# Splitting half of the down-projection weights with an accumulating DMA, with buffer counts rebalanced between the block pool and the weight pool

A Trainium2 kernel in Tile, reviewed for correctness before it was run.

## The reference

~~~python
import jax, jax.numpy as jnp
from jax import lax
import numpy as np
D_MODEL = 2048
BATCH = 1
SEQ = 256
DEPTH = 1
HEAD_DIM = 128
N_HEADS_DIL = 8
N_HEADS_SB = 8
DIL_PATTERNS = ((128, 1), (512, 4), (2048, 16))
BLOCK = 128
ROT_DIM = HEAD_DIM // 4
ROPE_THETA = 500000.0
D_FF = 4 * D_MODEL
PLE_DIM = 256
EPS = 1e-6
W_DIL = N_HEADS_DIL * HEAD_DIM
W_SB = N_HEADS_SB * HEAD_DIM
D_IN = 3 * W_DIL + 3 * W_SB + 2 * D_MODEL
kernel_name = "hybrid_dilated_stickbreaking_gated_block"
def rmsnorm(x, g):
    xf = x.astype(jnp.float32)
    y = xf * lax.rsqrt(jnp.mean(xf * xf, axis=-1, keepdims=True) + EPS)
    return (y * g.astype(jnp.float32)).astype(x.dtype)
def partial_rope(x, pos):
    half = ROT_DIM // 2
    inv = ROPE_THETA ** (-jnp.arange(0, ROT_DIM, 2, dtype=jnp.float32) / ROT_DIM)
    ang = pos[:, None] * inv[None, :]
    cos = jnp.cos(ang)[None, :, None, :]
    sin = jnp.sin(ang)[None, :, None, :]
    xr = x[..., :ROT_DIM].astype(jnp.float32)
    x1, x2 = xr[..., :half], xr[..., half:]
    rot = jnp.concatenate([x1 * cos - x2 * sin, x2 * cos + x1 * sin], axis=-1)
    return jnp.concatenate([rot.astype(x.dtype), x[..., ROT_DIM:]], axis=-1)
def dilated_window(q, k, v, window, dilation):
    B, S, H, Dh = q.shape
    W = window // dilation
    assert W <= BLOCK
    M = S // dilation
    Mp = -(-M // BLOCK) * BLOCK
    nb = Mp // BLOCK
    def to_blocks(t):
        t = t.astype(jnp.float32).reshape(B, M, dilation, H, Dh).transpose(0, 2, 3, 1, 4)
        t = jnp.pad(t, ((0, 0), (0, 0), (0, 0), (0, Mp - M), (0, 0)))
        return t.reshape(B, dilation, H, nb, BLOCK, Dh)
    qb, kb, vb = to_blocks(q), to_blocks(k), to_blocks(v)
    def with_prev(t):
        prev = jnp.pad(t, ((0, 0), (0, 0), (0, 0), (1, 0), (0, 0), (0, 0)))[:, :, :, :-1]
        return jnp.concatenate([prev, t], axis=-2)
    kw, vw = with_prev(kb), with_prev(vb)
    s = jnp.einsum('bdhnqe,bdhnke->bdhnqk', qb, kw) * (HEAD_DIM ** -0.5)
    n_i = jnp.arange(nb)[:, None, None]
    q_i = jnp.arange(BLOCK)[None, :, None]
    k_i = jnp.arange(2 * BLOCK)[None, None, :]
    dist = BLOCK + q_i - k_i
    valid = (dist >= 0) & (dist <= W) & ((n_i > 0) | (k_i >= BLOCK))
    s = jnp.where(valid, s, -jnp.inf)
    m = jnp.max(s, axis=-1, keepdims=True)
    e = jnp.exp(s - m)
    den = jnp.sum(e, axis=-1, keepdims=True)
    o = jnp.einsum('bdhnqk,bdhnke->bdhnqe', e, vw) / den
    lse = (m + jnp.log(den))[..., 0]
    o = o.reshape(B, dilation, H, Mp, Dh)[:, :, :, :M].transpose(0, 3, 1, 2, 4).reshape(B, S, H, Dh)
    lse = lse.reshape(B, dilation, H, Mp)[:, :, :, :M].transpose(0, 3, 1, 2).reshape(B, S, H)
    return o, lse
def dilated_mixture(q, k, v):
    outs, lses = [], []
    for window, dilation in DIL_PATTERNS:
        o, l = dilated_window(q, k, v, window, dilation)
        outs.append(o)
        lses.append(l)
    o = jnp.stack(outs, axis=0)
    w = jax.nn.softmax(jnp.stack(lses, axis=0), axis=0)
    return jnp.sum(w[..., None] * o, axis=0)
def stick_breaking(q, k, v):
    B, S, H, Dh = q.shape
    nq = S // BLOCK
    qf = q.astype(jnp.float32).transpose(0, 2, 1, 3)
    kf = k.astype(jnp.float32).transpose(0, 2, 1, 3)
    vf = v.astype(jnp.float32).transpose(0, 2, 1, 3)
    qblocks = qf.reshape(B, H, nq, BLOCK, Dh).transpose(2, 0, 1, 3, 4)
    key_pos = jnp.arange(S)
    def one_block(args):
        qb, n = args
        z = jnp.einsum('bhqe,bhke->bhqk', qb, kf) * (HEAD_DIM ** -0.5)
        q_pos = n * BLOCK + jnp.arange(BLOCK)
        causal = key_pos[None, :] < q_pos[:, None]
        log_1mb = jnp.where(causal, jax.nn.log_sigmoid(-z), 0.0)
        after = lax.cumsum(log_1mb, axis=3, reverse=True) - log_1mb
        a = jnp.where(causal, jnp.exp(jax.nn.log_sigmoid(z) + after), 0.0)
        return jnp.einsum('bhqk,bhke->bhqe', a, vf)
    o = lax.map(one_block, (qblocks, jnp.arange(nq)))
    return o.transpose(1, 0, 3, 2, 4).reshape(B, S, H, Dh)
def setup_inputs(seed: int = 0) -> dict:
    key = jax.random.key(seed)
    ks = jax.random.split(key, 16)
    def w(k, shape, fan_in):
        return jax.random.normal(k, shape, jnp.float32) * (fan_in ** -0.5)
    def gain(k, shape):
        return 1.0 + 0.05 * jax.random.normal(k, shape, jnp.float32)
    return {
        "x": jax.random.normal(ks[0], (BATCH, SEQ, D_MODEL), jnp.float32),
        "p": jax.random.normal(ks[1], (DEPTH, BATCH, SEQ, PLE_DIM), jnp.float32),
        "g_mix": gain(ks[2], (DEPTH, D_MODEL)),
        "w_in": w(ks[3], (DEPTH, D_MODEL, D_IN), D_MODEL),
        "qn_gain": gain(ks[4], (DEPTH, HEAD_DIM)),
        "kn_gain": gain(ks[5], (DEPTH, HEAD_DIM)),
        "w_branch_a": w(ks[6], (DEPTH, W_DIL, D_MODEL), W_DIL),
        "w_branch_b": w(ks[7], (DEPTH, W_SB, D_MODEL), W_SB),
        "w_out": w(ks[8], (DEPTH, D_MODEL, D_MODEL), D_MODEL),
        "g_mlp": gain(ks[9], (DEPTH, D_MODEL)),
        "w_up": w(ks[10], (DEPTH, D_MODEL, D_FF), D_MODEL),
        "w_down": w(ks[11], (DEPTH, D_FF, D_MODEL), D_FF),
        "g_ple": gain(ks[12], (DEPTH, D_MODEL)),
        "w_ple_gate": w(ks[13], (DEPTH, D_MODEL, D_MODEL), D_MODEL),
        "w_ple_proj": w(ks[14], (DEPTH, PLE_DIM, D_MODEL), PLE_DIM),
    }
def reference(x, p, g_mix, w_in, qn_gain, kn_gain, w_branch_a, w_branch_b, w_out,
              g_mlp, w_up, w_down, g_ple, w_ple_gate, w_ple_proj):
    B, S, _ = x.shape
    pos = jnp.arange(S, dtype=jnp.float32)
    splits = np.cumsum([W_DIL, W_DIL, W_DIL, W_SB, W_SB, W_SB, D_MODEL])
    for i in range(DEPTH):
        h = rmsnorm(x, g_mix[i])
        proj = h @ w_in[i]
        qa, ka, va, qb, kb, vb, ga, gb = jnp.split(proj, splits, axis=-1)
        qa = qa.reshape(B, S, N_HEADS_DIL, HEAD_DIM)
        ka = ka.reshape(B, S, N_HEADS_DIL, HEAD_DIM)
        va = va.reshape(B, S, N_HEADS_DIL, HEAD_DIM)
        qa = partial_rope(rmsnorm(qa, qn_gain[i]), pos)
        ka = partial_rope(rmsnorm(ka, kn_gain[i]), pos)
        ya = dilated_mixture(qa, ka, va).astype(x.dtype).reshape(B, S, W_DIL)
        qb = qb.reshape(B, S, N_HEADS_SB, HEAD_DIM)
        kb = kb.reshape(B, S, N_HEADS_SB, HEAD_DIM)
        vb = vb.reshape(B, S, N_HEADS_SB, HEAD_DIM)
        yb = stick_breaking(qb, kb, vb).astype(x.dtype).reshape(B, S, W_SB)
        merged = jax.nn.sigmoid(ga) * (ya @ w_branch_a[i]) + jax.nn.sigmoid(gb) * (yb @ w_branch_b[i])
        x = x + merged @ w_out[i]
        hm = rmsnorm(x, g_mlp[i])
        x = x + jnp.square(jax.nn.relu(hm @ w_up[i])) @ w_down[i]
        hp = rmsnorm(x, g_ple[i])
        x = x + (p[i] @ w_ple_proj[i]) * jax.nn.sigmoid(hp @ w_ple_gate[i])
    return x
_drawn_inputs = setup_inputs
def setup_inputs(seed=0):
    import zlib
    import numpy as np
    out = dict(_drawn_inputs(seed))
    spreads = {}
    factors = {'qn_gain': 8.0, 'kn_gain': 8.0, 'g_ple': 24.015}
    for name, (base, spread) in spreads.items():
        noise = np.random.default_rng([zlib.crc32(name.encode()), seed]).standard_normal(out[name].shape)
        drawn = base * np.exp(spread * noise) if base else spread * noise
        out[name] = __import__('jax').numpy.asarray(drawn.astype(out[name].dtype))
    for name, factor in factors.items():
        out[name] = (out[name] * factor).astype(out[name].dtype)
    return out
~~~

## The kernel before

This version passed the check below.

~~~python
import math
from contextlib import ExitStack
import numpy as np
import concourse.bass as bass
import concourse.tile as tile
from concourse import mybir
from concourse._compat import with_exitstack
F32 = mybir.dt.float32
F32R = mybir.dt.float32r
AF = mybir.ActivationFunctionType
ALU = mybir.AluOpType
AX = mybir.AxisListType
PSUM = bass.MemoryType.PSUM
P = 128
T = 256
D = 2048
DT = D // P
DFF = 8192
NH = 8
DH = 128
ROT = 32
HALF = ROT // 2
EPS = 1e-6
SCALE = DH ** -0.5
NEG = -1e30
PATTERNS = ((128, 1), (512, 4), (2048, 16))
C_ID, C_ONES, C_TRI, C_LOGC, C_SBM, C_COS, C_SIN = 0, 128, 256, 384, 768, 1152, 1184
C_END = 1216
WARM = 1
def shape_constants():
    c = np.zeros((P, C_END), np.float32)
    c[:, C_ID:C_ID + P] = np.eye(P)
    c[:, C_ONES:C_ONES + P] = 1.0
    i = np.arange(P)
    c[:, C_TRI:C_TRI + P] = i[:, None] >= i[None, :]
    t, s = np.arange(T)[:, None], np.arange(T)[None, :]
    count = np.zeros((T, T), np.int64)
    for window, dil in PATTERNS:
        count += (t >= s) & (t - s <= window) & ((t - s) % dil == 0)
    logc = np.where(count > 0, np.log(np.maximum(count, 1)), NEG)
    c[:, C_LOGC:C_LOGC + P] = logc[:P, :P]
    c[:, C_LOGC + P:C_LOGC + 3 * P] = logc[P:]
    later = np.where(s.T < t.T, 0.0, NEG)
    c[:, C_SBM:C_SBM + T] = later[:P]
    c[:, C_SBM + T:C_SBM + T + P] = later[P:, P:]
    inv = (500000.0 ** (-np.arange(0, ROT, 2) / ROT)).astype(np.float32)
    ang = (np.arange(T, dtype=np.float32)[:, None] * inv[None, :]).astype(np.float64)
    for tt in range(2):
        c[:, C_COS + tt * HALF:C_COS + (tt + 1) * HALF] = np.cos(ang[tt * P:(tt + 1) * P])
        c[:, C_SIN + tt * HALF:C_SIN + (tt + 1) * HALF] = np.sin(ang[tt * P:(tt + 1) * P])
    return c
@with_exitstack
def layer_kernel(ctx: ExitStack, tc: tile.TileContext, xt, pt, gains, qkg, cst,
                 wa, wb, wba, wbb, wo, wup, wdn, wpg, wpp, out):
    nc = tc.nc
    const = ctx.enter_context(tc.tile_pool(name="const", bufs=1))
    blk = ctx.enter_context(tc.tile_pool(name="blk", bufs=15))
    wts = ctx.enter_context(tc.tile_pool(name="wts", bufs=3))
    work = ctx.enter_context(tc.tile_pool(name="work", bufs=2))
    W1, W2 = 8, 7
    psum = ctx.enter_context(tc.tile_pool(name="psum", bufs=4, space=PSUM))
    def block(shape, dtype, name):
        return blk.tile(shape, dtype, tag="blk", name=name)
    def bank(tag):
        return psum.tile([P, 512], F32, tag=tag, name=f"ps_{tag}")
    def split(hi, lo, src, scale=None):
        if scale is None:
            nc.scalar.activation(hi, src, AF.Copy)
            nc.vector.tensor_tensor(lo, src, hi.bitcast(F32), op=ALU.subtract)
        else:
            nc.scalar.activation(hi, src, AF.Copy, scale=scale)
            nc.vector.scalar_tensor_tensor(lo, src, scale, hi.bitcast(F32),
                                           op0=ALU.mult, op1=ALU.subtract)
    def load(src, nk, cols):
        raw = wts.tile([P, nk, cols], F32, tag="raw", name="raw")
        nc.sync.dma_start(raw.rearrange("p k c -> p (k c)"), src)
        return raw
    def split_weights(raw, nk, cols, step=None):
        step = step or 1024 // cols
        parts = []
        for k0 in range(0, nk, step):
            n = min(step, nk - k0)
            wh = wts.tile([P, n, cols], F32R, tag="wh", name="wh")
            wl = wts.tile([P, n, cols], F32R, tag="wl", name="wl")
            split(wh, wl, raw[:, k0:k0 + n, :])
            parts += [(wh[:, i, :], wl[:, i, :]) for i in range(n)]
        return parts
    def weights(src, nk, cols):
        return split_weights(load(src, nk, cols), nk, cols)
    clock = [0.0]
    pending = []
    def later(us, fn, *args):
        pending.append((clock[0] + us, len(pending), fn, args))
    def advance(us):
        clock[0] += us
        while True:
            due = [e for e in pending if e[0] <= clock[0]]
            if not due:
                return
            e = min(due, key=lambda e: e[:2])
            pending.remove(e)
            e[2](*e[3])
    def flat(a):
        return a.rearrange("p a t -> p (a t)")
    def group_t(chunks, rhs, tag="mm"):
        ps = [bank(tag) for _ in range(2)]
        last, kt = len(rhs) - 1, 0
        for src in chunks:
            for wh, wl in src if isinstance(src, list) else weights(src, 8, 256):
                for j in range(2):
                    c = slice(j * P, (j + 1) * P)
                    nc.tensor.matmul(ps[j], wh[:, c], flat(rhs[kt]), start=kt == 0, stop=False)
                    nc.tensor.matmul(ps[j][:, :T], wl[:, c], rhs[kt][:, 0, :], start=False,
                                     stop=kt == last)
                kt += 1
                advance(0.65)
        return ps
    def group_m(chunks, lhs, load=lambda src: weights(src, 4, 512)):
        ps = [bank("mm") for _ in range(2)]
        last, kt = len(lhs) - 1, 0
        for src in chunks:
            for wh, wl in load(src):
                for tt in range(2):
                    t = slice(tt * P, (tt + 1) * P)
                    nc.tensor.matmul(ps[tt], lhs[kt][:, 0, t], wh, start=kt == 0, stop=False)
                    nc.tensor.matmul(ps[tt], lhs[kt][:, 0, t], wl, start=False, stop=False)
                    nc.tensor.matmul(ps[tt], lhs[kt][:, 1, t], wh, start=False, stop=kt == last)
                kt += 1
                advance(1.3)
        return ps
    def halves(ps):
        t = work.tile([P, T], F32, tag="w1", name="ev", bufs=W1)
        s = work.tile([P, T], F32, tag="w1", name="es", bufs=W1)
        nc.scalar.activation(t, ps[:, T:], AF.Copy)
        nc.vector.tensor_tensor(s, ps[:, :T], t, op=ALU.add)
        return s
    def rsqrt(y, v, n):
        s = work.tile([P, n], F32, tag=f"rs{n}", name="rs_s", bufs=1)
        nc.scalar.activation(s, v, AF.Sqrt)
        nc.vector.reciprocal(y, s)
        nc.vector.tensor_tensor(s, y, y, op=ALU.mult)
        nc.vector.tensor_tensor(s, s, v, op=ALU.mult)
        nc.vector.tensor_scalar(s, s, -0.5, 1.5, op0=ALU.mult, op1=ALU.add)
        nc.vector.tensor_tensor(y, y, s, op=ALU.mult)
    def norm_rows(sq, tag):
        ps = bank("at")
        nc.tensor.matmul(ps[:, :T], ones, sq, start=True, stop=True)
        v = work.tile([P, T], F32, tag="w1", name="nv", bufs=W1)
        nc.vector.tensor_scalar(v, ps[:, :T], 1.0 / D, EPS, op0=ALU.mult, op1=ALU.add)
        rb = work.tile([P, T], F32, tag="rb", name=tag, bufs=1)
        rsqrt(rb, v, T)
        return rb
    x = [block([P, 8, T], F32, f"x{i}") for i in range(2)]
    gn = const.tile([P, 3, DT], F32, name="gn")
    nc.scalar.dma_start(gn, gains)
    warm = work.tile([P, 512], F32, tag="w2", name="warm", bufs=W2)
    nc.vector.memset(warm, 0.0)
    for _ in range(WARM):
        nc.tensor.matmul(bank("at"), warm[:, :P], warm, start=True, stop=True)
    cs = const.tile([P, C_END], F32, name="cs")
    gq = const.tile([P, 2, DH], F32, name="gq")
    ident = cs[:, C_ID:C_ID + P]
    ones = cs[:, C_ONES:C_ONES + P]
    tri = cs[:, C_TRI:C_TRI + P]
    logc = cs[:, C_LOGC:C_LOGC + 3 * P]
    sbm = cs[:, C_SBM:C_SBM + 3 * P]
    def xs(k):
        return x[k // 8][:, k % 8, :]
    def new_acts(name, n=DT):
        tiles = [block([P, 4, 2, T], F32R, f"{name}{i}") for i in range(n // 4)]
        return [tiles[k // 4][:, k % 4, :, :] for k in range(n)]
    h = new_acts("h")
    def load_x(a, b):
        nc.sync.dma_start(x[a // 8][:, a % 8:(b - 1) % 8 + 1, :], xt[:, a:b, :])
    def first_weights(c):
        k = 4 * c
        if c == 0:
            raw = wts.tile([P, 4, 512], F32, tag="raw", name="raw")
            for a, b in ((0, 1), (1, 2), (2, 4)):
                load_x(a, b)
                nc.sync.dma_start(raw[:, a:b, :].rearrange("p k c -> p (k c)"),
                                  wa[0, 0, :, a * 512:b * 512])
        else:
            load_x(k, k + 4)
            raw = load(wa[0, c], 4, 512)
        for i in range(k, k + 4):
            split(h[i][:, 0, :], h[i][:, 1, :], xs(i), gn[:, 0, i:i + 1])
        if c == 3:
            nc.sync.dma_start(cs, cst)
            nc.sync.dma_start(gq, bass.AP(tensor=qkg.tensor, offset=qkg.offset,
                                          ap=[[0, P], [DH, 2], [1, DH]]))
        return split_weights(raw, 4, 512, 1 if c == 0 else 2)
    acc = work.tile([P, T], F32, tag="acc", name="acc", bufs=1)
    def squares(i):
        q = work.tile([P, 2, T], F32, tag="w2", name="q", bufs=W2)
        nc.scalar.activation(q, x[i // 4][:, (i % 4) * 2:(i % 4) * 2 + 2, :], AF.Square)
        if i == 0:
            nc.gpsimd.tensor_tensor(acc, q[:, 0, :], q[:, 1, :], op=ALU.add)
        else:
            for j in range(2):
                nc.gpsimd.tensor_tensor(acc, acc, q[:, j, :], op=ALU.add)
    def token_norm():
        ps = bank("at")
        for tt in range(2):
            nc.tensor.matmul(ps[:, tt:tt + 1], acc[:, tt * P:(tt + 1) * P], ones[:, 0:1],
                             start=True, stop=True)
        v = work.tile([P, 2], F32, tag="tv", name="tv", bufs=1)
        nc.vector.tensor_scalar(v, ps[:, :2], 1.0 / D, EPS, op0=ALU.mult, op1=ALU.add)
        r = const.tile([P, 2], F32, name="rt")
        rsqrt(r, v, 2)
        return r
    qT = block([P, NH, T], F32, "qT")
    kT = block([P, NH, T], F32, "kT")
    va = block([P, 2, NH * DH], F32, "va")
    def qk_norm(ps, tt, g, gain, dst):
        raw = work.tile([P, 4, DH], F32, tag="w2", name="qraw", bufs=W2)
        sq = work.tile([P, 4, DH], F32, tag="w2", name="qsq", bufs=W2)
        nc.scalar.activation(raw.rearrange("p h d -> p (h d)"), ps, AF.Copy, scale=rt[:, tt:tt + 1])
        nc.vector.tensor_tensor(sq, raw, raw, op=ALU.mult)
        v = work.tile([P, 4], F32, tag="qv", name="qv")
        r = work.tile([P, 4], F32, tag="qr", name="qr")
        nc.vector.tensor_reduce(v, sq, axis=AX.X, op=ALU.add)
        nc.vector.tensor_scalar(v, v, 1.0 / DH, EPS, op0=ALU.mult, op1=ALU.add)
        rsqrt(r, v, 4)
        qn = work.tile([P, 4, DH], F32, tag="w2", name="qn", bufs=W2)
        nc.vector.tensor_tensor(qn, raw, r[:, :, None].to_broadcast([P, 4, DH]), op=ALU.mult)
        nc.gpsimd.tensor_tensor(qn, qn, gain[:, None, :].to_broadcast([P, 4, DH]), op=ALU.mult)
        ro = work.tile([P, 4, 4, HALF], F32, tag="ro", name="ro", bufs=1)
        x1, x2 = qn[:, :, :HALF], qn[:, :, HALF:ROT]
        cos = cs[:, C_COS + tt * HALF:C_COS + (tt + 1) * HALF][:, None, :].to_broadcast([P, 4, HALF])
        sin = cs[:, C_SIN + tt * HALF:C_SIN + (tt + 1) * HALF][:, None, :].to_broadcast([P, 4, HALF])
        for n, (a, b) in enumerate(((x1, cos), (x2, sin), (x2, cos), (x1, sin))):
            nc.gpsimd.tensor_tensor(ro[:, n], a, b, op=ALU.mult)
        nc.gpsimd.tensor_tensor(x1, ro[:, 0], ro[:, 1], op=ALU.subtract)
        nc.gpsimd.tensor_tensor(x2, ro[:, 2], ro[:, 3], op=ALU.add)
        later(22, qk_transpose, qn, tt, g, dst)
    def qk_transpose(qn, tt, g, dst):
        tp = bank("at")
        for i in range(4):
            nc.tensor.transpose(tp[:, i * P:(i + 1) * P], qn[:, i, :], ident)
        nc.scalar.activation(dst[:, 4 * g:4 * g + 4, tt * P:(tt + 1) * P],
                             tp.rearrange("p (h t) -> p h t", h=4), AF.Copy)
    rt = None
    for n, (dst, gain) in enumerate(((qT, gq[:, 0, :]), (kT, gq[:, 1, :]))):
        for g in range(2):
            if rt is None:
                ps = group_m(range(4), h, first_weights)
                for i in range(8):
                    squares(i)
                rt = token_norm()
                rb = norm_rows(acc, "rb0")
            else:
                ps = group_m([wa[2 * n + g, c] for c in range(4)], h)
            for tt in range(2):
                qk_norm(ps[tt], tt, g, gain, dst)
    def values(dst, first):
        for g in range(2):
            ps = group_m([wa[first + g, c] for c in range(4)], h)
            for tt in range(2):
                nc.scalar.activation(dst[:, tt, g * 512:(g + 1) * 512], ps[tt], AF.Copy,
                                     scale=rt[:, tt:tt + 1])
    values(va, 4)
    def attend(y, hd, at, v):
        o = bank("at")
        c = slice(hd * DH, (hd + 1) * DH)
        nc.tensor.matmul(o[:, :T], v[:, 0, c], at[:, :T], start=True, stop=False)
        nc.tensor.matmul(o[:, P:T], v[:, 1, c], at[:, T:T + P], start=False, stop=True)
        split(y[hd][:, 0, :], y[hd][:, 1, :], o[:, :T])
    def dilated_head(hd):
        s = bank("at")
        nc.tensor.matmul(s[:, :P], qT[:, hd, :P], kT[:, hd, :P], start=True, stop=True)
        nc.tensor.matmul(s[:, P:3 * P], qT[:, hd, P:], kT[:, hd, :], start=True, stop=True)
        z = work.tile([P, 3 * P], F32, tag="w2", name="z", bufs=W2)
        nc.vector.scalar_tensor_tensor(z, s[:, :3 * P], SCALE, logc, op0=ALU.mult, op1=ALU.add)
        st = work.tile([P, 4], F32, tag="st", name="st")
        parts = (slice(0, P), slice(P, 3 * P))
        for i, c in enumerate(parts):
            nc.vector.tensor_reduce(st[:, i:i + 1], z[:, c], axis=AX.X, op=ALU.max, negate=True)
        e = work.tile([P, 3 * P], F32, tag="w2", name="e", bufs=W2)
        for i, c in enumerate(parts):
            nc.scalar.activation(e[:, c], z[:, c], AF.Exp, bias=st[:, i:i + 1],
                                 accum_out=st[:, 2 + i:3 + i])
        rd = work.tile([P, 2], F32, tag="rd", name="rd")
        nc.vector.reciprocal(rd, st[:, 2:4])
        for i, c in enumerate(parts):
            nc.vector.tensor_scalar(e[:, c], e[:, c], rd[:, i:i + 1], None, op0=ALU.mult)
        later(6, dilated_transpose, hd, e)
    def dilated_transpose(hd, e):
        tp = bank("at")
        for i in range(3):
            nc.tensor.transpose(tp[:, i * P:(i + 1) * P], e[:, i * P:(i + 1) * P], ident)
        at = work.tile([P, 3 * P], F32, tag="w2", name="aT", bufs=W2)
        nc.scalar.activation(at, tp[:, :3 * P], AF.Copy)
        later(3, attend, ya, hd, at, va)
    def sb_head(hd):
        s = bank("at")
        nc.tensor.matmul(s[:, :T], kS[:, hd, :P], qS[:, hd, :], start=True, stop=True)
        nc.tensor.matmul(s[:, T:T + P], kS[:, hd, P:], qS[:, hd, P:], start=True, stop=True)
        z = work.tile([P, 3 * P], F32, tag="w2", name="z", bufs=W2)
        nc.vector.scalar_tensor_tensor(z, s[:, :3 * P], SCALE, sbm, op0=ALU.mult, op1=ALU.add)
        a = work.tile([P, 3 * P], F32, tag="w2", name="a", bufs=W2)
        nc.scalar.activation(a, z, AF.Abs)
        nc.scalar.activation(a, a, AF.Exp, scale=-1.0)
        nc.scalar.activation(a, a, AF.Ln, bias=1.0)
        sp = work.tile([P, 3 * P], F32, tag="w2", name="sp", bufs=W2)
        nc.vector.scalar_tensor_tensor(sp, z, 0.0, a, op0=ALU.max, op1=ALU.add)
        if hd % 2 == 0:
            sb_pair[:] = [[z], [work.tile([P, 6 * P], F32R, tag=n, name=n, bufs=1)
                                for n in ("sph", "spl")]]
        else:
            sb_pair[0].append(z)
        i, (hi, lo) = hd % 2, sb_pair[1]
        for o, src in ((i * T, sp[:, :T]), (2 * T + i * P, sp[:, T:])):
            c = slice(o, o + src.shape[-1])
            split(hi[:, c], lo[:, c], src)
        if i:
            later(8, sb_weights, hd, *sb_pair)
    def sb_weights(hd, zs, parts):
        c, d = bank("at"), bank("at")
        c2 = c.rearrange("p (h t) -> p h t", h=2)
        for n, sp in enumerate(parts):
            nc.tensor.matmul(c, tri_r, sp[:, :2 * T], start=n == 0, stop=False)
            nc.tensor.matmul(c2[:, :, P:], ones_r, sp[:, 2 * T:], start=False, stop=n == 1)
            nc.tensor.matmul(d[:, :2 * P], tri_r, sp[:, 2 * T:], start=n == 0, stop=n == 1)
        for i, z in enumerate(zs):
            nc.vector.tensor_tensor(z[:, :T], z[:, :T], c2[:, i, :], op=ALU.subtract)
            nc.vector.tensor_tensor(z[:, T:], z[:, T:], d[:, i * P:(i + 1) * P], op=ALU.subtract)
            at = work.tile([P, 3 * P], F32, tag="w2", name="aS", bufs=W2)
            nc.scalar.activation(at, z, AF.Exp)
            later(8 + 3 * i, attend, yb, hd - 1 + i, at, vb)
    ya = new_acts("ya", NH)
    qS = block([P, NH, T], F32, "qS")
    kS = block([P, NH, T], F32, "kS")
    nc.scalar.preload_act_table_set("natural_log_exp_and_others")
    for n, dst in enumerate((qS, kS)):
        for g in range(4):
            later(2, dilated_head, 4 * n + g)
            ps = group_t([wb[4 * n + g, c] for c in range(2)], h)
            for j in range(2):
                nc.vector.tensor_tensor(dst[:, 2 * g + j, :], halves(ps[j]), rb, op=ALU.mult)
    vb = block([P, 2, NH * DH], F32, "vb")
    values(vb, 6)
    yb = new_acts("yb", NH)
    sb_pair = []
    tri_r = const.tile([P, P], F32R, name="tri_r")
    ones_r = const.tile([P, P], F32R, name="ones_r")
    nc.scalar.activation(tri_r, tri, AF.Copy)
    nc.scalar.activation(ones_r, ones, AF.Copy)
    ga = [block([P, 8, T], F32, f"ga{i}") for i in range(2)]
    def gs(k):
        return ga[k // 8][:, k % 8, :]
    for g in range(8):
        later(2, sb_head, g)
        ps = group_t([wb[8 + g, c] for c in range(2)], h)
        for j in range(2):
            nc.vector.tensor_tensor(gs(2 * g + j), halves(ps[j]), rb, op=ALU.mult)
    for g in range(8):
        ps = group_t([wba[g, 0]], ya)
        for j in range(2):
            k = 2 * g + j
            nc.scalar.activation(gs(k), gs(k), AF.Sigmoid)
            nc.vector.tensor_tensor(gs(k), gs(k), halves(ps[j]), op=ALU.mult)
    m = new_acts("m")
    for g in range(8):
        pg = group_t([wb[16 + g, c] for c in range(2)], h)
        sg = []
        for j in range(2):
            s = work.tile([P, T], F32, tag="w1", name="sg", bufs=W1)
            nc.vector.tensor_tensor(s, halves(pg[j]), rb, op=ALU.mult)
            nc.scalar.activation(s, s, AF.Sigmoid)
            sg.append(s)
        ps = group_t([wbb[g, 0]], yb)
        for j in range(2):
            k = 2 * g + j
            nc.vector.tensor_tensor(sg[j], sg[j], halves(ps[j]), op=ALU.mult)
            nc.vector.tensor_tensor(sg[j], sg[j], gs(k), op=ALU.add)
            split(m[k][:, 0, :], m[k][:, 1, :], sg[j])
    def residual(k, ps, h, gain, acc):
        t = work.tile([P, T], F32, tag="w1", name="ev", bufs=W1)
        nc.scalar.activation(t, ps[:, T:], AF.Copy)
        nc.vector.tensor_tensor(xs(k), xs(k), ps[:, :T], op=ALU.add)
        nc.vector.tensor_tensor(xs(k), xs(k), t, op=ALU.add)
        if h is None:
            return
        split(h[k][:, 0, :], h[k][:, 1, :], xs(k), gn[:, gain, k:k + 1])
        if k == 0:
            nc.gpsimd.tensor_tensor(acc, xs(k), xs(k), op=ALU.mult)
        else:
            s = work.tile([P, T], F32, tag="w1", name="xq", bufs=W1)
            nc.gpsimd.tensor_tensor(s, xs(k), xs(k), op=ALU.mult)
            nc.gpsimd.tensor_tensor(acc, acc, s, op=ALU.add)
    h2 = new_acts("h2_")
    acc = work.tile([P, T], F32, tag="acc", name="acc", bufs=1)
    for g in range(8):
        ps = group_t([wo[g, c] for c in range(2)], m)
        for j in range(2):
            residual(2 * g + j, ps[j], h2, 1, acc)
    rbs = []
    later(8, lambda: rbs.append(norm_rows(acc, "rb1")))
    em, eparts = [], []
    def es(k):
        return em[k // 8][:, k % 8, :]
    def embedding():
        em.extend(block([P, 8, T], F32, f"em{i}") for i in range(2))
        praw = work.tile([P, 2, T], F32, tag="w2", name="praw", bufs=W2)
        nc.sync.dma_start(praw, pt)
        pr = block([P, 2, 2, T], F32R, "pr")
        prs = [pr[:, k, :, :] for k in range(2)]
        for k in range(2):
            split(prs[k][:, 0, :], prs[k][:, 1, :], praw[:, k, :])
        for g in range(8):
            later(10.4 * g + 8, embedding_group, g, prs)
    def embedding_group(g, prs):
        if g % 4 == 0:
            eparts.extend(weights(wpp[g // 4], 8, 256))
        ps = group_t([eparts[2 * g:2 * g + 2]], prs, "at")
        for j in range(2):
            t = work.tile([P, T], F32, tag="w1", name="ev", bufs=W1)
            nc.scalar.activation(t, ps[j][:, T:], AF.Copy)
            nc.vector.tensor_tensor(es(2 * g + j), ps[j][:, :T], t, op=ALU.add)
    for q in range(4):
        u = new_acts(f"u{q}_")
        if q == 3:
            embedding()
        for g in range(8):
            ps = group_t([wup[8 * q + g, c] for c in range(2)], h2)
            for j in range(2):
                s = halves(ps[j])
                nc.vector.tensor_tensor(s, s, rbs[0], op=ALU.mult)
                r = work.tile([P, T], F32, tag="w1", name="r2", bufs=W1)
                nc.vector.scalar_tensor_tensor(r, s, 0.0, s, op0=ALU.max, op1=ALU.mult)
                split(u[2 * g + j][:, 0, :], u[2 * g + j][:, 1, :], r)
        if q == 3:
            h3 = new_acts("h3_")
            acc = work.tile([P, T], F32, tag="acc", name="acc", bufs=1)
        for g in range(8):
            ps = group_t([wdn[g, 2 * q + c] for c in range(2)], u)
            for j in range(2):
                residual(2 * g + j, ps[j], h3 if q == 3 else None, 2, acc)
    later(8, lambda: rbs.append(norm_rows(acc, "rb2")))
    def gate_out(k, s):
        g = work.tile([P, T], F32, tag="w1", name="g", bufs=W1)
        o = work.tile([P, T], F32, tag="w1", name="o", bufs=W1)
        nc.vector.tensor_tensor(g, s, rbs[1], op=ALU.mult)
        nc.scalar.activation(g, g, AF.Sigmoid)
        nc.vector.tensor_tensor(o, g, es(k), op=ALU.mult)
        nc.vector.tensor_tensor(o, o, xs(k), op=ALU.add)
        nc.sync.dma_start(out[k], o)
    for g in range(7):
        ps = group_t([wpg[g, c] for c in range(2)], h3)
        for j in range(2):
            gate_out(2 * g + j, halves(ps[j]))
    parts = [weights(wpg[7, c], 8, 256) for c in range(2)]
    for j in range(2):
        ps = bank("mm")[:, :T]
        c = slice(j * P, (j + 1) * P)
        for kt, (wh, wl) in enumerate(parts[0] + parts[1]):
            nc.tensor.matmul(ps, wh[:, c], h3[kt][:, 0, :], start=kt == 0, stop=False)
            nc.tensor.matmul(ps, wh[:, c], h3[kt][:, 1, :], start=False, stop=False)
            nc.tensor.matmul(ps, wl[:, c], h3[kt][:, 0, :], start=False, stop=kt == DT - 1)
        gate_out(14 + j, ps)
def tiles_t(w, nk=8):
    k, n = w.shape
    w = w.reshape(k // (P * nk), nk, P, n // 256, 256).transpose(3, 0, 2, 1, 4)
    return np.ascontiguousarray(w).reshape(n // 256, k // (P * nk), P, nk * 256)
def tiles_m(w):
    k, n = w.shape
    w = w.reshape(k // (P * 4), 4, P, n // 512, 512).transpose(3, 0, 2, 1, 4)
    return np.ascontiguousarray(w).reshape(n // 512, k // (P * 4), P, 4 * 512)
def columns(a):
    t, k = a.shape
    return np.ascontiguousarray(a.reshape(t, k // P, P).transpose(2, 1, 0))
def kernel(x, p, g_mix, w_in, qn_gain, kn_gain, w_branch_a, w_branch_b, w_out,
           g_mlp, w_up, w_down, g_ple, w_ple_gate, w_ple_proj):
    import concourse.bacc as bacc
    from concourse.bass_utils import run_bass_kernel_spmd as run
    w = np.asarray(w_in)[0]
    wd = NH * DH
    token_major = np.concatenate([w[:, :3 * wd], w[:, 5 * wd:6 * wd]], axis=1)
    feature_major = np.concatenate([w[:, 3 * wd:5 * wd], w[:, 6 * wd:]], axis=1)
    arrays = {
        "xt": columns(np.asarray(x)[0]),
        "pt": columns(np.asarray(p)[0, 0]),
        "gains": np.ascontiguousarray(np.stack(
            [np.asarray(g)[0].reshape(DT, P).T for g in (g_mix, g_mlp, g_ple)], axis=1)),
        "qkg": np.stack([np.asarray(qn_gain)[0], np.asarray(kn_gain)[0]]),
        "cst": shape_constants(),
        "wa": tiles_m(token_major),
        "wb": tiles_t(feature_major),
        "wba": tiles_t(np.asarray(w_branch_a)[0]),
        "wbb": tiles_t(np.asarray(w_branch_b)[0]),
        "wo": tiles_t(np.asarray(w_out)[0]),
        "wup": tiles_t(np.asarray(w_up)[0]),
        "wdn": tiles_t(np.asarray(w_down)[0]),
        "wpg": tiles_t(np.asarray(w_ple_gate)[0]),
        "wpp": tiles_t(np.asarray(w_ple_proj)[0], 2).reshape(2, 4, P, 512).transpose(0, 2, 1, 3)
        .reshape(2, P, 2048),
    }
    arrays = {f"in_{k}": np.ascontiguousarray(v) for k, v in arrays.items()}
    nc = bacc.Bacc("TRN2", target_bir_lowering=False, num_devices=1)
    args = [nc.dram_tensor(n, a.shape, mybir.dt.from_np(a.dtype), kind="ExternalInput").ap()
            for n, a in arrays.items()]
    out = nc.dram_tensor("out", (DT, P, T), F32, kind="ExternalOutput").ap()
    with tile.TileContext(nc) as tc:
        layer_kernel(tc, *args, out)
    r = run(nc, [arrays], core_ids=[0])
    got = np.asarray(r.results[0]["out"])
    return np.ascontiguousarray(got.transpose(2, 0, 1)).reshape(1, T, D)
~~~

## The change

The kernel splits each fp32 weight into a float32r high part and a float32r residual so that matmuls keep near-fp32 accuracy. For the first chunk of each down-projection group, the change takes the residual's subtraction off VectorE. ScalarE writes the negated rounded weight into `wl`, and a GpSimd-issued DMA then adds the raw weight onto it. The split tiles get four buffers instead of three to cover the DMA's latency, paid for by one slot of the `blk` pool.

~~~diff
--- before.py
+++ after.py
@@ -53,9 +53,9 @@
 def layer_kernel(ctx: ExitStack, tc: tile.TileContext, xt, pt, gains, qkg, cst,
                  wa, wb, wba, wbb, wo, wup, wdn, wpg, wpp, out):
     nc = tc.nc
     const = ctx.enter_context(tc.tile_pool(name="const", bufs=1))
-    blk = ctx.enter_context(tc.tile_pool(name="blk", bufs=15))
+    blk = ctx.enter_context(tc.tile_pool(name="blk", bufs=14))
     wts = ctx.enter_context(tc.tile_pool(name="wts", bufs=3))
     work = ctx.enter_context(tc.tile_pool(name="work", bufs=2))
     W1, W2 = 8, 7
     psum = ctx.enter_context(tc.tile_pool(name="psum", bufs=4, space=PSUM))
@@ -74,20 +74,27 @@
     def load(src, nk, cols):
         raw = wts.tile([P, nk, cols], F32, tag="raw", name="raw")
         nc.sync.dma_start(raw.rearrange("p k c -> p (k c)"), src)
         return raw
-    def split_weights(raw, nk, cols, step=None):
+    def split_weights(raw, nk, cols, step=None, by_dma=False):
         step = step or 1024 // cols
         parts = []
         for k0 in range(0, nk, step):
             n = min(step, nk - k0)
-            wh = wts.tile([P, n, cols], F32R, tag="wh", name="wh")
-            wl = wts.tile([P, n, cols], F32R, tag="wl", name="wl")
-            split(wh, wl, raw[:, k0:k0 + n, :])
+            wh = wts.tile([P, n, cols], F32R, tag="wh", name="wh", bufs=4)
+            wl = wts.tile([P, n, cols], F32R, tag="wl", name="wl", bufs=4)
+            if by_dma:
+                src = raw[:, k0:k0 + n, :]
+                nc.scalar.activation(wl, src, AF.Copy, scale=-1.0)
+                nc.scalar.activation(wh, src, AF.Copy)
+                nc.gpsimd.dma_start(wl.rearrange("p k c -> p (k c)"),
+                                    src.rearrange("p k c -> p (k c)"), accum_op=ALU.add)
+            else:
+                split(wh, wl, raw[:, k0:k0 + n, :])
             parts += [(wh[:, i, :], wl[:, i, :]) for i in range(n)]
         return parts
-    def weights(src, nk, cols):
-        return split_weights(load(src, nk, cols), nk, cols)
+    def weights(src, nk, cols, by_dma=False):
+        return split_weights(load(src, nk, cols), nk, cols, by_dma=by_dma)
     clock = [0.0]
     pending = []
     def later(us, fn, *args):
         pending.append((clock[0] + us, len(pending), fn, args))
@@ -105,9 +112,10 @@
     def group_t(chunks, rhs, tag="mm"):
         ps = [bank(tag) for _ in range(2)]
         last, kt = len(rhs) - 1, 0
         for src in chunks:
-            for wh, wl in src if isinstance(src, list) else weights(src, 8, 256):
+            parts = src if isinstance(src, list) else src() if callable(src) else weights(src, 8, 256)
+            for wh, wl in parts:
                 for j in range(2):
                     c = slice(j * P, (j + 1) * P)
                     nc.tensor.matmul(ps[j], wh[:, c], flat(rhs[kt]), start=kt == 0, stop=False)
                     nc.tensor.matmul(ps[j][:, :T], wl[:, c], rhs[kt][:, 0, :], start=False,
@@ -433,9 +441,10 @@
         if q == 3:
             h3 = new_acts("h3_")
             acc = work.tile([P, T], F32, tag="acc", name="acc", bufs=1)
         for g in range(8):
-            ps = group_t([wdn[g, 2 * q + c] for c in range(2)], u)
+            ps = group_t([lambda c=c: weights(wdn[g, 2 * q + c], 8, 256, by_dma=c == 0)
+                          for c in range(2)], u)
             for j in range(2):
                 residual(2 * g + j, ps[j], h3 if q == 3 else None, 2, acc)
     later(8, lambda: rbs.append(norm_rows(acc, "rb2")))
     def gate_out(k, s):
~~~

## The check

The check is the build for the chip, then a run in the instruction-level simulator with its race detector on. The run must end, and the outputs must be finite and agree with the reference within bounds. The ways it can end:

A. it passes
B. a data race: two accesses to the same memory (SBUF, PSUM or DRAM) that nothing orders, a PSUM bank conflict among them
C. a semaphore race: a wait that different increments can meet, or an increment or clear that is not ordered with a wait and can change what the wait sees
D. deadlock or hang: instructions wait on each other for ever, whether the build finds the cycle, the simulator stops, or the run times out
E. NaN or inf turns up in an output or on the way
F. wrong values: finite, but they differ from the reference by more than the check allows
G. a read of memory that was never written or still holds another tile's data, or an access out of bounds
H. the build refuses the kernel: no space, an operand or instruction that the hardware rules do not allow, or a check of the builder such as low-precision accumulation
I. the chip stops the program with an error

## The review, before the run

**`blk` slots, the riskiest count.** Every `blk` tile is at most 8 KiB, and the pool drops from 15 slots to 14.
- Up to `vb`, nothing has to be released: x 2, h 4, qT, kT, va, ya 2, qS, kS, vb = 14.
- `ga0`, `yb0` and `ga1` then take the slots of qT, kT and va. Their last readers, `dilated_head(7)` and its `attend`, are emitted before `vb` is first written.
- `yb1` is first written by `attend` for head 4, late in group 6 of the stick-breaking loop. Live then: x 2, h 4, ya 2, qS, kS, vb, ga 2, yb0 = 14. `yb1` would be the fifteenth, so it must wait where it did not before.

**Does that wait close a cycle?** qS and kS are released after the score matmuls of `sb_head(7)`, emitted in group 7, after head 4's `attend`. Those matmuls need qS, kS and one "at" bank, and nothing from `yb1`.
- The order of "at" tiles is c, d of heads 4/5, s6, o4, o5, s7. Only o4 and o5 are held by the blocked splits. c, d and s6 drain through VectorE, so s7 gets one of four banks.
- The `w2` tiles `aS` are released by the `attend` matmuls, which do not need `yb1`.
- Weight tiles, `mm` banks and `w1` tiles of groups 6 and 7 do not touch `yb1`. The next new `blk` tile is m0, much later.

Tile may run other ready work past the stalled split, so this costs a delay and is not a deadlock.

**Later stages.** The merge phase needs x 2, h 4, ga 2, yb 2 and m. ga0 is dead after g=3, so the peak is about 13. The MLP with two generations of u needs 2+4+4+4 = 14. The q=3 phase needs x 2, h2 4, u 4, em 2, pr 1 = 13. With h3 it is 12 or 13.

**SBUF space.** `blk` gives back 8 KiB. `wh` and `wl` each take 4 KiB more, so the total is unchanged at about 207 KiB. The Trainium skill's "SBUF — State Buffer" page gives about 208 KiB usable with the DMA descriptor scratch already subtracted, so a first GpSimd DMA needs no new room.

**The accumulating DMA, the place of least trust.** `wl` is float32r and `src` is fp32, so the transfer both casts and accumulates. The skill's "DMA: Bandwidth & Descriptors" page ties each feature to the GpSimd path, and the code uses `nc.gpsimd.dma_start`. Whether the builder accepts both together on float32r is not shown. Both sides are contiguous [128, 1024], each destination element is named once, and 1024 elements stay below the page's 2048-element accumulate limit.

**Ordering.** ScalarE writes all of `wl` before the DMA, and the DMA's write to the same tile makes Tile order it behind that write. Matmuls reading `wl` wait for the DMA. `raw` is read by ScalarE and the DMA, and its slot is released only after both. No manual semaphores exist; Tile generates the counts.

**Numerics.** `scale=-1.0` is exact, and rounding is symmetric in sign, so `wl` starts as minus `wh`. Adding `src` gives `src - hi`, the same residual as `split`. A missing final rounding would matter only near 2^-24 relative.

**`wh`/`wl` slots.** Both tags use `bufs=4` at their only allocation site. `eparts` holds two slots of each through the first two of its four embedding groups, leaving two instead of one.

**Python.** The lambda binds `c`. `g` and `q` are read within the same iteration, because `group_t` calls it at once. Lists, callables and access patterns are told apart in that order, and access patterns should not be callable. Two pieces of four k-tiles cover `nk=8` in bounds. No uninitialised read: ScalarE fills the whole `wl` before it is accumulated on.

The slot wait closes on paper, and the DMA is legal by each rule taken singly.

A 0.68, B 0.03, C 0.01, D 0.10, E 0.01, F 0.04, G 0.01, H 0.11, I 0.01

Forecast: A.

## The result

The version passed the check. It also gave the right result on a Trainium2 chip.

## An earlier try

An earlier version of this change was refused by the build:

~~~text
ValueError: Not enough space for pool "work" with 32.34375 kb per partition, max_allocated=0 in MemoryType.SB. There was 24.875 kb per partition left
  Pool allocated at kernel.py:59
  line 514, in kernel: layer_kernel(tc, *args, out)
~~~

From that version to this one:

~~~diff
--- before.py
+++ after.py
@@ -54,7 +54,7 @@
                  wa, wb, wba, wbb, wo, wup, wdn, wpg, wpp, out):
     nc = tc.nc
     const = ctx.enter_context(tc.tile_pool(name="const", bufs=1))
-    blk = ctx.enter_context(tc.tile_pool(name="blk", bufs=15))
+    blk = ctx.enter_context(tc.tile_pool(name="blk", bufs=14))
     wts = ctx.enter_context(tc.tile_pool(name="wts", bufs=3))
     work = ctx.enter_context(tc.tile_pool(name="work", bufs=2))
     W1, W2 = 8, 7
~~~

## Which parts matter

Each of these was run through the same check:

- the change without its part at lines 57 to 57 (from `blk = ctx.enter_context(tc.tile_pool(name="blk", bufs=15))`) of the kernel before: was refused by the build ("ValueError: Not enough space for pool "work" with 32.34375 kb per partition, max_allocated=0 in MemoryType.SB. There was 24.875 kb per partition left /   Pool allocated at kernel.py:59 /   line 514, in kernel: layer_kernel(tc, *args, out)")

## Why

**Space.** This is the only part of the change that a run without it isolates. The change gives `wh` and `wl` one more 4 KiB buffer each, which is 8 KiB per partition. Every `blk` slot is 8 KiB, set for example by `qT` at 8 × 256 × 4 bytes. With 15 slots the build stopped: pool "work" needs 32.34375 kb and 24.875 kb were left, a shortfall of 7.46875. Dropping one slot returns 8, so 32.875 are left and about half a KiB is spare. The earlier try and the run without line 57 give the same refusal.

**Fourteen `blk` slots.** Late in the stick-breaking loop x 2, h 4, ya 2, qS, kS, vb, ga 2 and yb0 make 14. The next tile is `yb1`. In code order its first write is the `split` in `attend` for head 4, near the end of group 6. The last readers of qS and kS are the score matmuls of `sb_head(7)`, in group 7. So the waiter stands before the holder's last use.

This is safe because those matmuls need only qS, kS and one "at" bank. Outputs o4 and o5 can be stuck behind `yb1`, but c, d and s6 drain without it, which leaves banks of the four free. Ready work may move ahead of the stalled write, and the build found no cycle. A score that depended on `yb1`, or so few "at" banks that o4 and o5 filled them, would have kept qS and kS from being released ahead of `yb1` (not run). A 13-slot pool was not run either.

In the MLP, x 2, h2 4 and two generations of u make exactly 14. There the readers of the old u precede the writers that would wait for its slots.

**The accumulating DMA.** There are 4 × 8 × 2 = 64 of these DMAs, since only `c == 0` uses them and each chunk is cut in two. For each, `nc.scalar.activation(wl, src, AF.Copy, scale=-1.0)` fills the whole of `wl`. The DMA then reads and writes the same tile, so Tile orders it after that write and orders the matmuls after the DMA. The DMA also reads `raw`, so that slot is not refilled until it ends. The race detector reported nothing.

Accumulating and casting into float32r are both tied to the GpSimd path by the Trainium skill's "DMA: Bandwidth & Descriptors" page, and the code uses `nc.gpsimd.dma_start`. The build accepted the two together. The same line on `nc.sync` would break that rule (not run).

**Numerics.** `wl` starts as minus the rounded weight, provided rounding is symmetric in sign. Adding `src` gives `src - hi`, the value that `split` computes, provided the DMA does not round `src` to float32r before it adds. Without `scale=-1.0` the second part would be about twice the weight instead of a small residual, and the output would be wrong (not run).

**Deferred loading.** The lambda binds `c`, and `group_t` calls it within the same `g` and `q`. Each chunk is therefore loaded and split at its turn, as before.

**Not settled.** No run varies the DMA, its queue, the scale or the buffer counts of `wh` and `wl` by itself. How often `yb1` waited, whether it waited at all in the built schedule, and whether the change saves time are not shown. How the DMA rounds into float32r, and whether before or after the add, is not shown either; only that the outputs stayed within bounds.

## On a chip

The chip run gave the right result, so the combined cast and accumulate, which a simulator pass alone leaves open, ran there without spoiling the output. What stays open is timing: the skill's "SBUF — State Buffer" page says that descriptor writing for GpSimd-issued DMAs is held up while VectorE runs a 2-port mode, and no timing is shown here.

## The review in hindsight

The forecast was right. The step that carried most weight was the slot count: the review found that "`yb1` would be the fifteenth, so it must wait where it did not before", then followed qS and kS to their last readers in `sb_head(7)` and showed that s7 still gets an "at" bank. The build agreed that there is no cycle.

Its space line, "`blk` gives back 8 KiB. `wh` and `wl` each take 4 KiB more, so the total is unchanged", is what the refused version confirms. Comparing with a version already known to build was the sound way to close it.

One sentence went beyond its support: "A missing final rounding would matter only near 2^-24 relative" gives a size that nothing shown backs, since the width of float32r is not stated. The forecast did not depend on it. The doubt about cast plus accumulate on float32r was fairly placed and could not be closed by reading alone; the build showed that the two are accepted together, and the chip run's result was right.

## What to carry to other kernels

When a change adds buffers to one SBUF pool, add up bytes per partition over all pools: here 8 KiB more without a slot given back was refused at the build. When a pool loses a slot, find the tile that now has to wait, find the last reader of the slot it will take, and check that this reader needs nothing held behind the waiter. When a DMA casts or accumulates, check that it is issued from GpSimd, that something orders later readers behind it and, when it accumulates, that its destination is fully written first and that the DMA waits for that write.
